# A change to a kernel

A Trainium2 kernel in Tile. Each change is traced through the code before it is run; then its result is given, and at the end why.

## The inputs

From the reference program:

~~~python
D_MODEL = 1024
BATCH = 1
SEQ = 256
DEPTH = 2
GRID_W = 64
CTX_LEN = 256
EPS = 1e-6
CONV_WIDTH = 512
CONV_K = 3
DA_HEADS = 4
DA_HEAD_DIM = 64
DA_V_DIM = 2 * DA_HEAD_DIM
DA_WIDTH = DA_HEADS * DA_V_DIM
EVEN_IN = 3 * CONV_WIDTH + 3 * DA_WIDTH
EVEN_MIX = CONV_WIDTH + DA_WIDTH
Q_BLOCK = 128
ROPE_BASE = 10000.0
LRU_WIDTH = 1024
LRU_BLOCKS = 8
LRU_BLOCK = LRU_WIDTH // LRU_BLOCKS
LRU_CONV_K = 4
LRU_C = 8.0
N_GROUPS = 4
EXPERTS_PER_GROUP = 4
N_EXPERTS = N_GROUPS * EXPERTS_PER_GROUP
D_EXPERT = 512
TOP_K = 2
N_EVEN = (DEPTH + 1) // 2
N_ODD = DEPTH // 2
kernel_name = "hybrid_conv_diffattn_rglru_hmoe_dit"
~~~

The reference program's inputs, by name, type and shape:

~~~text
x: float32 [1, 256, 1024]
c: float32 [1, 1024]
ctx: float32 [1, 256, 1024]
c_ctx: float32 [1024]
ada_w: float32 [2, 1024, 6144]
ada_b: float32 [2, 6144]
norm_mix: float32 [2, 1024]
norm_ffn: float32 [2, 1024]
ev_w_in: float32 [1, 1024, 3072]
ev_conv_w: float32 [1, 3, 512]
ev_conv_b: float32 [1, 512]
ev_q_norm: float32 [1, 64]
ev_k_norm: float32 [1, 64]
ev_lam_q1: float32 [1, 64]
ev_lam_k1: float32 [1, 64]
ev_lam_q2: float32 [1, 64]
ev_lam_k2: float32 [1, 64]
ev_sub_norm: float32 [1, 128]
ev_w_out: float32 [1, 1024, 1024]
od_w_in: float32 [1, 1024, 2048]
od_conv_w: float32 [1, 2, 4, 1024]
od_conv_b: float32 [1, 2, 1024]
od_w_a: float32 [1, 2, 8, 128, 128]
od_b_a: float32 [1, 2, 1024]
od_w_x: float32 [1, 2, 8, 128, 128]
od_b_x: float32 [1, 2, 1024]
od_lam: float32 [1, 2, 1024]
od_w_out: float32 [1, 1024, 1024]
moe_w_grp: float32 [2, 1024, 4]
moe_b_grp: float32 [2, 4]
moe_w_rt: float32 [2, 1024, 4, 4]
moe_b_rt: float32 [2, 4, 4]
moe_w_gate: float32 [2, 16, 1024, 512]
moe_w_up: float32 [2, 16, 1024, 512]
moe_w_down: float32 [2, 16, 512, 1024]
~~~

## The kernel

This version passes the check below. Parts that the changes do not touch are left out, as marked.

~~~python
import math
from collections import deque
from contextlib import ExitStack, nullcontext
import concourse.bass as bass
import concourse.tile as tile
from concourse import mybir
from concourse._compat import with_exitstack
F = mybir.dt.float32
R = mybir.dt.float32r
BF = mybir.dt.bfloat16
I32 = mybir.dt.int32
AF = mybir.ActivationFunctionType
ALU = mybir.AluOpType
AX = mybir.AxisListType.X
D = 1024
KD = 8
NT = 4
NU = 21
NP = 11
EPS = 1e-6
NE = 16
NL = 2
CAP0 = 128
CAP1 = 64
BIG = 4096
HEADS = 4
HD = 64
LAM0 = 0.8 - 0.6 * math.exp(-0.3 * 0)
@with_exitstack
def backbone(ctx: ExitStack, tc: tile.TileContext, a: dict, out: bass.AP):
    nc = tc.nc
    V, S, G, T = nc.vector, nc.scalar, nc.gpsimd, nc.tensor
    cst = ctx.enter_context(tc.tile_pool(name="cst", bufs=1))
    ps = ctx.enter_context(tc.tile_pool(name="ps", bufs=1, space=bass.MemoryType.PSUM))
    dr = ctx.enter_context(tc.tile_pool(name="dr", bufs=1, space=bass.MemoryType.DRAM))
    def view(t, shape, dt=F):
        n = math.prod(shape[1:])
        if dt != F:
            t = t.bitcast(dt)
        t = t[0:shape[0], 0:n]
        if len(shape) > 2:
            names = "abcd"[:len(shape) - 1]
            t = t.rearrange(f"p ({' '.join(names)}) -> p {' '.join(names)}", **dict(zip(names[1:], shape[2:])))
        return t
    class Ring:
        def __init__(self, pool, name, n, m):
            self.tiles = [pool.tile([128, m], F, name=f"{name}{i}") for i in range(n)]
            self.i = -1
        def next(self, shape, dt=F):
            self.i = (self.i + 1) % len(self.tiles)
            return view(self.tiles[self.i], shape, dt)
# ... lines 52 to 55 left out
    piece_turn = [0]
    def bank(shape, tag="a"):
        return (zs_ring if tag == "z" else as_ring).next(shape)
    def place(tag, n, shape, name, dt):
        m = n * 4 // mybir.dt.size(dt)
        return view(cst.tile([128, m], dt, name=name, tag=tag, bufs=1), shape)
    def piece(shape, name, dt=F):
        piece_turn[0] = (piece_turn[0] + 1) % NP
        return place(f"piece{piece_turn[0]}", 512, shape, name, dt)
    def unit(shape, name, dt=F):
        i = units.popleft()
        t = place(f"unit{i}", 2048, shape, name, dt)
        held[id(t)] = (t, i)
        return t
    def give(*vs):
        for v in vs:
            units.append(held.pop(id(v))[1])
    smalls = {}
    def small(shape, name, dt=F):
        key = (name, tuple(shape))
        if key not in smalls:
            smalls[key] = cst.tile(shape, dt, name=f"{name}_{len(smalls)}")
        return smalls[key]
# ... lines 79 to 81 left out
    def load_ahead(n=None):
        if n is not None:
            ahead[0] = n
        while todo and todo[0] and len(loaded) < ahead[0] and units:
            key, shape, src = todo.popleft()
            w = unit(shape, "w")
            nc.sync.dma_start(w, src)
            loaded.append((key, w))
    def resume(n):
        assert todo.popleft() is None
        load_ahead(n)
    def wtile(key):
        if not loaded:
            load_ahead(1)
        k, w = loaded.popleft()
        assert k == key, (k, key)
        load_ahead()
        return w
    def used(*ws):
        give(*ws)
        load_ahead()
    turn = [0]
    def lo_engine():
        turn[0] += 1
        return G if turn[0] % 6 == 0 else V
    def split(hi, lo, src, eng=None):
        S.activation(hi, src, AF.Copy)
        (eng or lo_engine()).tensor_sub(lo, src, hi.bitcast(F))
    def split_w(w):
        p = [unit(list(w.shape), "wsp", R) for _ in range(2)]
        c = w.shape[1] // 2
        for i in range(2):
            split(*[t[:, i * c:(i + 1) * c] for t in p], w[:, i * c:(i + 1) * c])
        used(w)
        return p
    final = [None]
    def mm3(o, l, r, start, stop):
        T.matmul(o, l[0], r[0], start=start, stop=False)
        T.matmul(o, l[0], r[1], start=False, stop=False)
        final[0] = T.matmul(o, l[1], r[0], start=False, stop=stop)
    def part(t, k):
        return [h[k // 4][:, k % 4] for h in t]
    def tokens_by(actT, key, nb):
        o = [bank([128, 512], "z") for _ in range(nb)]
        for k0 in range(0, KD, 4):
            p = split_w(wtile((*key, k0)))
            for kk in range(4):
                k = k0 + kk
                at = part(actT, k)
                for b in range(nb):
                    mm3(o[b], [t[:, b * 128:(b + 1) * 128] for t in at], [t[:, kk] for t in p], k == 0, k == KD - 1)
            give(*p)
        return o
    def split_cols(w, m, eng=None):
        p = unit([128, 2, KD, 128], "wsp", R)
        for k0 in (0, 4):
            split(p[:, 0, k0:k0 + 4], p[:, 1, k0:k0 + 4], w[:, k0:k0 + 4, m * 128:(m + 1) * 128], eng)
        return p
    def rows_by(actT, key, cols, between=lambda: None):
        w = wtile(key)
        o = None
        for m in range(2):
# ... lines 144 to 146 left out
            if m * cols % 512 == 0:
                o = bank([128, 512], "z")
            r = o[:, m * cols % 512:m * cols % 512 + cols]
            for k in range(KD):
                mm3(r, [p[:, i, k] for i in range(2)], [t[:, 0:cols] for t in part(actT, k)], k == 0, k == KD - 1)
                if k == 3:
                    between()
# ... lines 154 to 157 left out
    def evict(dst, src):
        evict_turn[0] += 1
        if evict_turn[0] % 2:
            S.activation(dst, src, AF.Copy)
        else:
            V.tensor_copy(dst, src)
    pi = piece([128, 128], "pi", I32)
    G.iota(pi, pattern=[[1, 128]], base=0, channel_multiplier=-1)
    ident = cst.tile([128, 128], F, name="ident")
    V.tensor_scalar(ident, pi, 0.0, None, op0=ALU.is_equal)
    before = cst.tile([128, 128], BF, name="before")
    V.tensor_scalar(before, pi, 0.0, None, op0=ALU.is_gt)
    ones_bf = cst.tile([128, 128], BF, name="ones_bf")
    V.memset(ones_bf, 1.0)
    io16 = cst.tile([128, 16], F, name="io16")
    G.iota(io16, pattern=[[1, 16]], base=0, channel_multiplier=0, allow_small_or_imprecise_dtypes=True)
    slot0 = cst.tile([128, 128], F, name="slot0")
    G.iota(slot0, pattern=[[1, 128]], base=0, channel_multiplier=0, allow_small_or_imprecise_dtypes=True)
    slot1 = cst.tile([128, 2, 64], F, name="slot1")
    G.iota(slot1, pattern=[[BIG, 2], [1, 64]], base=0, channel_multiplier=0, allow_small_or_imprecise_dtypes=True)
    fld = cst.tile([128, 2, NT, 3], F, name="fld")
    tok = cst.tile([128, NT], F, name="tok")
# ... lines 180 to 184 left out
    def load_x(s):
        n = ("x", "ctx")[s]
        xt[s] = unit([128, 2, D], "x" + n)
        nc.sync.dma_start(xt[s], a[n].rearrange("o (b p) d -> p (o b) d", p=128))
    def xb(b):
        return xt[b // 2][:, b % 2]
    cT = cst.tile([128, KD, 2], F, name="cT")
    nc.sync.dma_start(cT, a["cT"])
    normT = cst.tile([128, 2, KD], F, name="normT")
    nc.sync.dma_start(normT, a["normT"])
    def w_ada(l, g):
        todo.extend((("ada", l, g, k), [128, 2048], a["ada_w"][l, k * 128:(k + 1) * 128, g * 2048:(g + 1) * 2048])
                    for k in range(KD))
    def w_half(key, src):
        todo.extend(((*key, k0), [128, 4, 512], src[:, k0:k0 + 4]) for k0 in (0, 4))
    def w_rows(key, src):
        todo.append((key, [128, KD, 256], src))
    def w_first(l, es):
        for n in ("wg", "wu"):
            for k0 in (0, 4):
                todo.extend(((n, l, e, k0), [128, 4, 512], a[n][l, e][:, k0:k0 + 4]) for e in es)
    def w_second(l, es):
        for h in range(2):
            todo.extend((("wd", l, e, h), [128, 4, 512], a["wd"][l, e, h]) for e in es)
# ... lines 209 to 220 left out
    for e in range(NE):
        if e < NE - 1:
            w_first(0, [e + 1])
        w_second(0, [e])
    todo.append(None)
    for i in range(4):
        w_rows(("u", i), a["od_w_in"][4 + i])
        if i == 0:
            todo.extend((("wax", i), [128, 2, KD, 128], a["wax"][i]) for i in range(2))
    for i in range(4):
        w_rows(("y", i), a["od_w_in"][i])
    for k0 in (0, 4):
        todo.extend((("od_out", h, k0), [128, 4, 512], a["od_w_out"][h][:, k0:k0 + 4]) for h in range(2))
        if k0 == 0:
            w_ada(1, 2)
    w_first(1, [0, 1])
# ... lines 237 to 245 left out
    def constants():
        r = {}
        def load(n, shape, src, t=None):
            r[n] = cst.tile(shape, F, name=n) if t is None else view(t, shape)
            G.dma_start(r[n], src)
        def rows(n, m):
            return bass.AP(tensor=a[n].tensor, offset=a[n].offset, ap=[[0, 128], [1, m]])
# ... lines 253 to 263 left out
    sT = cst.tile([128, KD, 32], F, name="sT")
    V.memset(sT, 0.0)
    S.activation(sT[:, :, 0:2], cT, AF.Silu)
    mod, rows = {}, {}
    mods = deque(cst.tile([128, 512], F, name=f"mod{i}") for i in range(2))
    for t in mods:
        V.memset(t, 0.0)
    def ada(l, g, tag="z"):
        m = bank([128, 512], tag)
        r = mods[0]
        mods.rotate(-1)
        for s in range(2):
            G.dma_start(r[s::32], a["ada_b"][l, g * 2048:(g + 1) * 2048].rearrange("(j c) -> j c", j=4))
        if g == 2:
            gains = piece([64, 512], "gains")
            V.memset(gains, 0.0)
            for s in range(2):
                G.dma_start(gains[s::32], a["norm_ffn"][l].rearrange("(j c) -> j c", j=2))
        for k in range(KD):
            w = wtile(("ada", l, g, k))
            for j in range(4):
                T.matmul(m[32 * j:32 * j + 32], sT[:, k], w[:, j * 512:(j + 1) * 512],
                         start=(k == 0), stop=(k == KD - 1), tile_position=(0, 32 * j))
            used(w)
            if k < KD - 1:
                yield
        V.tensor_add(r, m, r)
        if g == 2:
            V.scalar_tensor_tensor(r[0:64], r[0:64], 1.0, gains, op0=ALU.add, op1=ALU.mult)
        mod[l, g] = r
        if g:
            rows[l, g] = dr.tile([2, 4, 512], F, name=f"rows{l}{g}")
            for s in range(2):
                nc.sync.dma_start(rows[l, g][s], r[s::32])
        yield
    def run(steps):
        for _ in steps:
            pass
    def mixer_scales(l):
        p = bank([128, 4, 128])
        for c in range(4):
            T.transpose(p[:, c], mod[l, 0][:, c * 128:(c + 1) * 128], ident)
        A = cst.tile([128, 2, KD], F, name=f"A{l}")
        B = cst.tile([128, 2, KD], F, name=f"B{l}")
        for s in range(2):
            for h in range(2):
                V.tensor_copy(B[:, s, 4 * h:4 * h + 4], p[:, :, 32 * h + s])
                V.scalar_tensor_tensor(A[:, s, 4 * h:4 * h + 4], p[:, :, 64 + 32 * h + s], 1.0,
                                       normT[:, l, 4 * h:4 * h + 4], op0=ALU.add, op1=ALU.mult)
        return A, B
    def row_tile(t, l, v, s):
        src = rows[l, v // 2][s, 2 * (v % 2):2 * (v % 2) + 2]
        nc.sync.dma_start(t, bass.AP(tensor=src.tensor, offset=src.offset, ap=[[0, 128], [1, D]]))
    def gate_rows(l, v, ns):
        t = unit([128, 2, D], "gates")
        for s in range(ns):
            row_tile(t[:, s], l, v, s)
        return t
    warmed = small([128, 1], "warmed")
    def warm(f, after=None):
        with tc.issue_after(after.ins) if after is not None else nullcontext():
            S.activation(warmed, ident[:, 0:1], f)
    def rsqrt(dst, ss, n, shape, tag=""):
        v = small(shape, "rs_v" + tag)
        V.tensor_scalar(v, ss, 1.0 / n, EPS, op0=ALU.mult, op1=ALU.add)
        y = small(shape, "rs_y" + tag)
        S.activation(y, v, AF.Sqrt)
        V.reciprocal(y, y)
        t = small(shape, "rs_t" + tag)
        V.tensor_mul(t, y, y)
        V.tensor_mul(t, t, v)
        V.tensor_scalar(t, t, -0.5, 1.5, op0=ALU.mult, op1=ALU.add)
        V.tensor_mul(dst, y, t)
    def normed_T(l, ready=lambda s: None):
        if l == 0:
            tiles = [[unit([128, 4, 512], "hT", R) for _ in range(2)] for _ in range(2)]
            hT = [[[t[:, :, s * 256:(s + 1) * 256] for t in h] for h in tiles] for s in range(2)]
        else:
            tiles = [[unit([128, KD, 256], "hT", R) for _ in range(2)] for _ in range(2)]
            hT = [[[t[:, 0:4], t[:, 4:8]] for t in pair] for pair in tiles]
        ss = small([128, NT], "ss")
        AB = None
        for s in range(2):
            ready(s)
            for b in (2 * s, 2 * s + 1):
                S.activation(piece([128, D], "sq", BF), xb(b), AF.Square, accum_out=ss[:, b:b + 1])
            r = small([128, 2], f"rstd{s}")
            rsqrt(r, ss[:, 2 * s:2 * s + 2], float(D), [128, 2], f"x{s}")
            xn = unit([128, 2, D], "xn")
            for b in range(2):
                V.tensor_scalar(xn[:, b], xb(2 * s + b), r[:, b:b + 1], None, op0=ALU.mult)
            if l == 0 or s == 1:
                give(xt[s])
            if AB is None:
                AB = mixer_scales(l)
            for k in range(0, KD, 2):
                p = bank([128, 2, 256])
                for i in range(2):
                    for b in range(2):
                        T.transpose(p[:, i, b * 128:(b + 1) * 128], xn[:, b, (k + i) * 128:(k + i + 1) * 128], ident)
                h = piece([128, 2, 256], "hk")
                A, B = [[t[:, s, k + i:k + i + 1] for i in range(2)] for t in AB]
                V.tensor_scalar(h[:, 0], p[:, 0], A[0], B[0], op0=ALU.mult, op1=ALU.add)
                S.activation(h[:, 1], p[:, 1], AF.Identity, scale=A[1], bias=B[1])
                split(*[t[k // 4][:, k % 4:k % 4 + 2] for t in hT[s]], h)
            give(xn)
        return tiles if l == 0 else (tiles, hT)
    def add_gated(b, h, y, g):
        hs = slice(h * 512, (h + 1) * 512)
        t = piece([128, 512], "gy")
        V.tensor_mul(t, y, g[:, hs])
        V.tensor_add(xb(b)[:, hs], xb(b)[:, hs], t)
    def out_proj(mixT, key, nb, gates):
        for h in range(2):
            ws = [split_w(wtile((key, h, k0))) for k0 in (0, 4)]
            for b in range(nb):
                y = bank([128, 512], "z")
                for k in range(KD):
                    mm3(y, [t[:, b * 128:(b + 1) * 128] for t in part(mixT, k)],
                        [t[:, k % 4] for t in ws[k // 4]], k == 0, k == KD - 1)
                add_gated(b, h, y, gates[:, b // 2])
            give(*ws[0], *ws[1])
    def even_mixer():
        lam = small([128, 4], "lam")
        pr = small([128, HD], "lpr")
        for i in range(2):
            V.scalar_tensor_tensor(pr, lamv[:, 2 * i], 1.0, lamv[:, 2 * i + 1], op0=ALU.mult, op1=ALU.mult,
                                   accum_out=lam[:, i:i + 1])
        S.activation(lam[:, 0:2], lam[:, 0:2], AF.Exp)
        V.tensor_sub(lam[:, 2:3], lam[:, 0:1], lam[:, 1:2])
        V.tensor_scalar(lam[:, 3:4], lam[:, 2:3], LAM0, -1.0, op0=ALU.add, op1=ALU.mult)
# ... lines 395 to 404 left out
        def heads(t, banks):
# ... lines 406 to 414 left out
            for b in range(NT):
# ... lines 416 to 418 left out
                if b < 2:
# ... lines 420 to 424 left out
                    V.tensor_add(t1, t1, t2.rearrange("p g i d -> p g (i d)"))
                else:
                    G.tensor_mul(t1, rw, qkg[:, t:t + 1].to_broadcast([128, 8, HD]))
                V.tensor_mul(rw, t1, rb)
            return raw
        def headsT(raw):
            tT = unit([128, HEADS, 512], "qT")
            for h in range(HEADS):
                p = bank([128, 512])
                for b in range(NT):
                    T.transpose(p[:, b * 128:(b + 1) * 128], raw[:, b, h * 128:(h + 1) * 128], ident)
                evict(tT[:, h], p)
            give(raw)
            return tT
# ... lines 439 to 448 left out
        def scores(h, b):
            nk = 512 if b < 2 else 256
            k0 = 512 - nk
            e = [piece([128, 512], "e") for _ in range(2)]
            mx = small([128, 8], f"mx{(h * NT + b) % 4}")
            sp = [bank([128, 512]) for _ in range(2)]
            for m in range(2):
                T.matmul(sp[m][:, 0:nk], qT[64 * m:64 * m + 64, h, b * 128:(b + 1) * 128],
                         kT[64 * m:64 * m + 64, h, k0:512], start=True, stop=True)
            for m in range(2):
                V.tensor_reduce(mx[:, m:m + 1], sp[m][:, 0:nk], axis=AX, op=ALU.max)
            V.tensor_scalar(mx[:, 2:4], mx[:, 0:2], -1.0 / 8.0, None, op0=ALU.mult)
            for m in range(2):
                S.activation(e[m][:, 0:nk], sp[m][:, 0:nk], AF.Exp, bias=mx[:, 2 + m:3 + m], scale=1.0 / 8.0,
                             accum_out=mx[:, 4 + m:5 + m])
            V.reciprocal(mx[:, 6:8], mx[:, 4:6])
            V.scalar_tensor_tensor(mx[:, 7:8], mx[:, 7:8], lam[:, 3:4], mx[:, 4:5], op0=ALU.mult, op1=ALU.mult)
            V.scalar_tensor_tensor(e[0][:, 0:nk], e[1][:, 0:nk], mx[:, 7:8], e[0][:, 0:nk], op0=ALU.mult, op1=ALU.add)
            return h, b, nk, e[0], mx, sp
        def values(st):
            h, b, nk, e, mx, (p, o) = st
            k0 = 512 - nk
            for c in range(nk // 128):
                T.transpose(p[:, c * 128:(c + 1) * 128], e[:, c * 128:(c + 1) * 128], ident)
            wT = piece([128, 512], "wT")
            S.activation(wT[:, 0:nk], p[:, 0:nk], AF.Copy)
            for c in range(nk // 128):
                T.matmul(o[:, 0:128], wT[:, c * 128:(c + 1) * 128], v[:, k0 // 128 + c, h * 128:(h + 1) * 128],
                         start=(c == 0), stop=(c == nk // 128 - 1))
            V.tensor_scalar(ob[:, b, h * 128:(h + 1) * 128], o[:, 0:128], mx[:, 6:7], None, op0=ALU.mult)
        def attention():
            st = None
            for h in range(HEADS):
                for b in range(NT):
                    nx = scores(h, b)
                    if st is not None:
                        values(st)
                    st = nx
                    yield
            values(st)
            yield
        att = attention()
        it = (o for i in range(6) for o in rows_by(hT, ("conv", i), 512, lambda: next(att, None)))
        for m in range(4):
            o = next(it)
# ... lines 494 to 505 left out
            if m in (1, 2):
                run(ada(0, m))
        next(it, None)
        run(ada(1, 0))
        run(att)
        give(*hT[0], *hT[1], qT, kT, v)
        mixT = [[unit([128, 4, 512], "mixT", R) for _ in range(2)] for _ in range(2)]
        for m in range(4):
            split(*part(mixT, m), outa[:, m])
        ss = small([128, NT, 4], "oss")
        for b in range(NT):
# ... lines 517 to 524 left out
        for h in range(HEADS):
            p = bank([128, 512])
            for b in range(NT):
                T.transpose(p[:, b * 128:(b + 1) * 128], ob[:, b, h * 128:(h + 1) * 128], ident)
            hi, lo = part(mixT, 4 + h)
            S.activation(hi, p, AF.Copy, scale=gs)
            V.scalar_tensor_tensor(lo, p, gs, hi.bitcast(F), op0=ALU.mult, op1=ALU.subtract)
        give(outa, ob)
        return mixT
    def moe_rows(l, ns):
        AB = []
        for s in range(ns):
            t = unit([128, 2, D], "AB")
            row_tile(t[:, 0], l, 4, s)
            row_tile(t[:, 1], l, 3, s)
            AB.append(t)
        return AB
    def moe_norm(l, nb, AB, fill=lambda: None):
        h2, ts = [], []
        lg = small([128, nb, 20], "lg")
        ss = small([128, NT], "ss2")
        def norm(b):
            if b % 2 == 0:
                ts.append(unit([128, 2, D], "h2"))
            j = piece([128, D], "sq", BF)
            S.activation(j, xb(b), AF.Square, accum_out=ss[:, b:b + 1])
            r = small([128, 1], f"rstd{b}")
            rsqrt(r, ss[:, b:b + 1], float(D), [128, 1], f"m{b}")
            h = ts[b // 2][:, b % 2]
            V.scalar_tensor_tensor(h, xb(b), r, AB[b // 2][:, 0], op0=ALU.mult, op1=ALU.mult)
            V.tensor_add(h, h, AB[b // 2][:, 1])
            h2.append(h)
        def logits(b):
            lp = bank([128, 20])
            for c0 in (0, 4):
                p = bank([128, 4, 128])
                for c in range(4):
                    T.transpose(p[:, c], h2[b][:, (c0 + c) * 128:(c0 + c + 1) * 128], ident)
                hT = piece([128, 4, 128], "h2T")
                evict(hT, p)
                for c in range(4):
                    T.matmul(lp, hT[:, c], wr[:, l, c0 + c], start=(c0 + c == 0), stop=(c0 + c == KD - 1))
            V.tensor_add(lg[:, b], lp, br[:, l])
# ... lines 568 to 575 left out
    def first_max(e, nb, oh, f, tag):
        m = small([128, nb], "fm_m" + tag)
        V.tensor_reduce(m, e, axis=AX, op=ALU.max)
        V.tensor_tensor(oh, e, m[:, :, None].to_broadcast([128, nb, 4]), op=ALU.is_lt)
        io4 = io16[:, None, 0:4].to_broadcast([128, nb, 4])
        V.scalar_tensor_tensor(oh, oh, 64.0, io4, op0=ALU.mult, op1=ALU.add)
        V.tensor_reduce(f, oh, axis=AX, op=ALU.min)
        V.tensor_tensor(oh, io4, f[:, :, None].to_broadcast([128, nb, 4]), op=ALU.is_equal)
        return m
    def route(nb, lg, cap):
        goh = small([128, nb, 4], "goh")
        gf = small([128, nb], "gf")
        gm = first_max(lg[:, :, 0:4], nb, goh, gf, "g")
        gx = small([128, nb, 4], "gx")
        V.tensor_tensor(gx, lg[:, :, 0:4], gm[:, :, None].to_broadcast([128, nb, 4]), op=ALU.subtract)
        S.activation(gx, gx, AF.Exp)
        psel = small([128, nb], "psel")
        V.tensor_reduce(psel, gx, axis=AX, op=ALU.add)
        V.reciprocal(psel, psel)
        es = small([128, nb, 4], "es")
        et = small([128, nb, 4, 4], "et")
        V.tensor_mul(et, lg[:, :, 4:20].rearrange("p b (g e) -> p b e g", g=4),
                     goh[:, :, None, :].to_broadcast([128, nb, 4, 4]))
        V.tensor_reduce(es, et, axis=AX, op=ALU.add)
        eoh = small([128, 2, nb, 4], "eoh")
        ef = small([128, 2, nb], "ef")
        m1 = first_max(es, nb, eoh[:, 0], ef[:, 0], "a")
        e2 = small([128, nb, 4], "e2")
        V.scalar_tensor_tensor(e2, eoh[:, 0], -1e30, es, op0=ALU.mult, op1=ALU.add)
        m2 = first_max(e2, nb, eoh[:, 1], ef[:, 1], "b")
        oh = small([128, 2, nb, 16], "oh")
        for i in range(2):
            V.tensor_mul(oh[:, i].rearrange("p b (g e) -> p b g e", g=4),
                         goh[:, :, :, None].to_broadcast([128, nb, 4, 4]),
                         eoh[:, i, :, None, :].to_broadcast([128, nb, 4, 4]))
        Mb = small([128, nb, 16], "Mb", BF)
        V.tensor_add(Mb, oh[:, 0], oh[:, 1])
        pp = bank([128, nb + 1, 16])
        for b in range(nb + 1):
            for c in range(min(b + 1, nb)):
                T.matmul(pp[:, b], before if c == b else ones_bf, Mb[:, c], start=(c == 0), stop=(c == min(b, nb - 1)))
        pos = small([128, 2, nb], "pos")
        tmp = small([128, 2, nb, 16], "rtmp")
        V.tensor_mul(tmp, oh, pp[:, None, 0:nb].to_broadcast([128, 2, nb, 16]))
        V.tensor_reduce(pos, tmp, axis=AX, op=ALU.add)
        w = small([128, 2, nb], "wsel")
        d = small([128, nb], "wd")
        V.tensor_sub(d, m2, m1)
        S.activation(d, d, AF.Exp)
        dn = small([128, nb], "wdn")
        V.tensor_scalar(dn, d, 1.0, None, op0=ALU.add)
        V.reciprocal(dn, dn)
        V.tensor_mul(w[:, 0], dn, psel)
        V.tensor_mul(w[:, 1], w[:, 0], d)
        key = small([128, 2, nb], "key")
        V.scalar_tensor_tensor(key, gf[:, None].to_broadcast([128, 2, nb]), 4.0, ef, op0=ALU.mult, op1=ALU.add)
        V.scalar_tensor_tensor(key, key, float(BIG), pos, op0=ALU.mult, op1=ALU.add)
        mc = small([128, 1], "mc")
        V.tensor_reduce(mc, pp[:, nb], axis=AX, op=ALU.max)
        over = small([128, 4], "over")
        V.tensor_scalar(over, slot0[:, 0:4], 128.0, float(cap), op0=ALU.mult, op1=ALU.add)
        V.tensor_scalar(over, over, mc, None, op0=ALU.is_lt)
        nr = small([128, 1], "nr")
        V.tensor_reduce(nr, over, axis=AX, op=ALU.add)
        nri = small([128, 1], "nri", I32)
        V.tensor_copy(nri, nr)
        return oh, pos, key, w, nri
    def put_parts(dst, p):
        if isinstance(dst, tuple):
            S.activation(dst[0], p, AF.Copy)
            V.tensor_sub(dst[1], p, dst[0].bitcast(F))
        else:
            evict(dst, p)
    def sliced(dst, c):
        return tuple(d[:, c] for d in dst) if isinstance(dst, tuple) else dst[:, c]
    def transposed(dst, src, nk):
        n = min(nk, 4)
        for c0 in range(0, nk, n):
            p = bank([128, n, 128])
            for c in range(n):
                T.transpose(p[:, c], src[:, (c0 + c) * 128:(c0 + c + 1) * 128], ident)
            put_parts(sliced(dst, slice(c0, c0 + n)), p)
        return dst
    def slots_by(actT, srcs, nk, done=used):
        o = bank([128, 512])
        n = 128 // len(srcs)
        for k0 in range(0, nk, 4):
            ws = [get(k0) for get in srcs]
            for k in range(4):
                for i, w in enumerate(ws):
                    T.matmul(o[i * n:(i + 1) * n], actT[:, k0 + k, i * n:(i + 1) * n], w[:, k],
                             start=(k0 + k == 0), stop=(k0 + k == nk - 1))
            done(*ws)
        return o
    silu = [None]
    def act_of(gp, up, gate=None):
        s = piece([128, 512], "silu")
        silu[0] = S.activation(s, gp, AF.Silu)
        t = piece([128, 512], "act")
        if gate is None:
            V.tensor_mul(t, up, s)
        else:
            V.scalar_tensor_tensor(t, up, gate, s, op0=ALU.mult, op1=ALU.mult)
        return t
    def down(t, y, srcs, done=used):
        actT = transposed(piece([128, 4, 128], "actT"), t, 4)
        for h in range(2):
            evict(y[:, h * 512:(h + 1) * 512], slots_by(actT, [s[h] for s in srcs], 4, done))
    def wget(n, l, e):
        return lambda k0: wtile((n, l, e, k0))
    def dget(l, e):
        return [lambda k0, h=h: wtile(("wd", l, e, h)) for h in range(2)]
    def slots_of(key, w, nb, target, off):
        Sl = piece([128, nb, 128], "Sl")
        Sw = piece([128, nb, 128], "Sw")
        ts = piece([128, 4, 128], "St")
        for b in range(nb):
            t = ts[:, b]
            V.tensor_scalar(Sl[:, b], target, key[:, 0, b:b + 1], off, op0=ALU.subtract, op1=ALU.is_equal)
            V.tensor_scalar(t, target, key[:, 1, b:b + 1], off, op0=ALU.subtract, op1=ALU.is_equal)
            V.tensor_scalar(Sw[:, b], Sl[:, b], w[:, 0, b:b + 1], None, op0=ALU.mult)
            V.scalar_tensor_tensor(Sw[:, b], t, w[:, 1, b:b + 1], Sw[:, b], op0=ALU.mult, op1=ALU.add)
            V.tensor_add(Sl[:, b], Sl[:, b], t)
        return Sl, Sw
    def gather_slots(hgT, h2, Sl):
        for c0 in range(0, KD, 4):
            p = bank([128, 4, 128])
            for c in range(4):
                k = c0 + c
                for b, h in enumerate(h2):
                    T.matmul(p[:, c], h[:, k * 128:(k + 1) * 128], Sl[:, b], start=(b == 0), stop=(b == len(h2) - 1))
            put_parts(sliced(hgT, slice(c0, c0 + 4)), p)
    def spill_rounds(l, cap, h2, key, w, nri, hy, buf, z=None):
        n = nc.values_load(nri[0:1, 0:1], min_val=0, max_val=4, skip_runtime_bounds_check_because="a sum of four compares")
        nb = len(h2)
        def keep(*ws):
            pass
        with tc.If(n > 0):
            more = unit([128, 2, D], "buf")
            buf = [view(t.rearrange("p a b -> p (a b)"), [128, 4, 512]) for t in (buf, more)]
            gates = gate_rows(l, 5, nb // 2)
            hgT, y = hy[:, 0].rearrange("p (k n) -> p k n", k=KD), hy[:, 1]
            turn = [0]
            if z is not None:
                V.memset(y, 0.0)
                for b in range(2 * NT):
                    G.dma_start(z[b * 128:(b + 1) * 128], y)
            cur = small([128, 128], "cur")
            V.tensor_scalar(cur, slot0, float(cap), None, op0=ALU.add)
            with tc.For_i(0, n, 1):
                with tc.For_i(0, NE, 1) as e:
                    def dyn(src):
                        def get(k0):
                            turn[0] += 1
                            t = buf[turn[0] % 2]
                            nc.sync.dma_start(t, src.rearrange("o p k f -> (o p) k f")[:, k0:k0 + 4])
                            return t
                        return get
                    Sl, Sw = slots_of(key, w, nb, cur, 0.0)
                    SwT = transposed(piece([128, nb, 128], "SwT"), Sw.rearrange("p b n -> p (b n)"), nb)
                    gather_slots(hgT, h2, Sl)
                    t = act_of(*[slots_by(hgT, [dyn(a[m][l, bass.ds(e, 1)])], KD, keep) for m in ("wg", "wu")])
                    down(t, y, [[dyn(a["wd"][l, bass.ds(e, 1), h]) for h in range(2)]], keep)
                    for b in range(nb):
                        for h in range(2):
                            o = bank([128, 512])
                            T.matmul(o, SwT[:, b], y[:, h * 512:(h + 1) * 512], start=True, stop=True)
                            add_gated(b, h, o, gates[:, b // 2])
                    V.tensor_scalar(cur, cur, float(BIG), None, op0=ALU.add)
                V.tensor_scalar(cur, cur, 128.0 - NE * BIG, None, op0=ALU.add)
            give(more, gates)
    def moe0(AB):
        steps = ada(1, 1)
        h2, ts, lg = moe_norm(0, NT, AB, lambda: [next(steps, None) for _ in range(2)])
        load_ahead(12)
        h2d = dr.tile([NT * 128, D], F, name="h2d")
# ... lines 752 to 758 left out
        V.tensor_mul(of, oh.rearrange("p i b e -> p (i b) e")[:, :, :, None].to_broadcast([128, 2 * NT, NE, 3]),
                     fld.rearrange("p i b f -> p (i b) f")[:, :, None, :].to_broadcast([128, 2 * NT, NE, 3]))
        tp = bank([128, NE, 3])
        for i in range(2):
            at = piece([128, NT, 128], "at")
# ... lines 764 to 775 left out
        z = dr.tile([2 * NT * 128, D], F, name="z")
# ... lines 777 to 779 left out
        def put(e, i):
            st = G.indirect_dma_start(
                out=z, out_offset=bass.IndirectOffsetOnAxis(ap=tid[:, e, 1:2], axis=0),
                in_=ys[:, i], in_offset=None, bounds_check=2 * NT * 128 - 1, oob_is_err=False)
            for q in puts:
                tc.declare_no_dep(st.ins, q.ins, reason="rows of other tokens")
            puts.append(st)
        def fetch(e):
            G.indirect_dma_start(out=hg[:, e % 2], out_offset=None, in_=h2d,
                                 in_offset=bass.IndirectOffsetOnAxis(ap=tid[:, e, 0:1], axis=0),
                                 bounds_check=NT * 128 - 1, oob_is_err=False)
# ... lines 791 to 796 left out
        def first(e):
            hgT = unit([128, 2, KD, 128], "hgT", R)
            parts = (hgT[:, 0], hgT[:, 1])
            if e == 0:
                gather_slots(parts, h2, own)
                give(*ts)
            else:
                transposed(parts, hg[:, e % 2], KD)
            hT = [[hgT[:, i, 0:4], hgT[:, i, 4:8]] for i in range(2)]
            o = [tokens_by(hT, (n, 0, e), 1)[0] for n in ("wg", "wu")]
            give(hgT)
            return act_of(*o, tg[:, e:e + 1])
        def second(e, t):
            at = (piece([128, 4, 128], "actT", R), piece([128, 4, 128], "actT", R))
            transposed(at, t, 4)
            for h in range(2):
                p = split_w(wtile(("wd", 0, e, h)))
                o = bank([128, 512])
                for k in range(4):
                    mm3(o, [a[:, k] for a in at], [a[:, k] for a in p], k == 0, k == 3)
                give(*p)
                hs = slice(h * 512, (h + 1) * 512)
                if e < NE - NL:
                    evict(ys[:, e % 2, hs], o)
                else:
                    y = yl[e - NE + NL]
                    put_parts((y[:, 0, hs], y[:, 1, hs]), o)
# ... lines 824 to 831 left out
        for e in range(NE):
            t2 = first(e + 1) if e + 1 < NE else None
            if e < NE - 3:
                fetch(e + 3)
# ... lines 836 to 839 left out
            if e == NE - NL - 1:
                yl = [unit([128, 2, D], "yl", R) for _ in range(NL)]
        warm(AF.Sqrt, silu[0])
        give(hg, ys)
        gates = gate_rows(0, 5, 2)
        own = unit([128, NL, NT, 128], "own", R)
        for j in range(NL):
            for b in range(NT):
                V.tensor_scalar(own[:, j, b], slot0, last[:, j, b:b + 1], None, op0=ALU.is_equal)
        zt = z.rearrange("(i b p) d -> i b p d", i=2, p=128)
        for b in range(NT):
            zb = unit([128, 2, D], "zb")
            for i in range(2):
                nc.sync.dma_start(zb[:, i], zt[i, b])
            G.tensor_add(zb[:, 0], zb[:, 0], zb[:, 1])
            V.tensor_mul(zb[:, 0], zb[:, 0], gates[:, b // 2])
            V.tensor_add(xb(b), xb(b), zb[:, 0])
            give(zb)
        resume(1)
        def ready(s):
            for b in (2 * s, 2 * s + 1):
                for h in range(2):
                    p = bank([128, 512], "az"[s])
                    for n in range(2 * NL):
                        T.matmul(p, own[:, n // 2, b], yl[n // 2][:, n % 2, h * 512:(h + 1) * 512],
                                 start=(n == 0), stop=(n == 2 * NL - 1))
                    add_gated(b, h, p, gates[:, s])
            if s == 1:
                give(gates, own, *yl)
        return ready
    def moe1(AB):
        nb = 2
        load_ahead(13)
        h2, ts, lg = moe_norm(1, nb, AB)
        oh, pos, key, w, nri = route(nb, lg, CAP1)
        ys = unit([128, 2, D], "ys")
        hgTs = unit([128, 2, D], "hgT")
        spill_rounds(1, CAP1, h2, key, w, nri, ys, hgTs)
        warm(AF.Silu)
        hgTs = hgTs.rearrange("p i (k n) -> p i k n", k=KD)
        acc = [[bank([128, 512], "z") for _ in range(2)] for _ in range(nb)]
        def first(pr):
            e = 2 * pr
            Sl, Sw = slots_of(key, w, nb, slot1.rearrange("p a b -> p (a b)"), -float(e * BIG))
            hgT = hgTs[:, pr % 2]
            gather_slots(hgT, h2, Sl)
            SwT = transposed(piece([128, nb, 128], "SwT"), Sw.rearrange("p b n -> p (b n)"), nb)
            return SwT, act_of(*[slots_by(hgT, [wget(n, 1, e + i) for i in range(2)], KD) for n in ("wg", "wu")])
        def second(pr, st):
            e = 2 * pr
            SwT, t = st
            y = ys[:, pr % 2]
            down(t, y, [dget(1, e + i) for i in range(2)])
            for b in range(nb):
                for h in range(2):
                    T.matmul(acc[b][h], SwT[:, b], y[:, h * 512:(h + 1) * 512], start=(pr == 0), stop=(pr == 7))
        st = first(0)
        for pr in range(NE // 2):
            st2 = first(pr + 1) if pr < 7 else None
            second(pr, st)
            st = st2
        gates = gate_rows(1, 5, 1)
        for b in range(nb):
            for h in range(2):
                add_gated(b, h, acc[b][h], gates[:, 0])
    def decay_rates():
        cl = cst.tile([128, 2, KD, 4], F, name="cl")
        lam = ocw[:, :, :, 7]
        t0, t1, t2, t3 = (cl[:, :, :, i] for i in range(4))
        V.tensor_scalar(t0, lam, -1.0, 0.0, op0=ALU.mult, op1=ALU.max)
        V.tensor_scalar(t1, lam, 0.0, 2.0, op0=ALU.min, op1=ALU.mult)
        V.tensor_sub(t1, t1, lam)
        S.activation(t1, t1, AF.Exp)
        V.tensor_scalar(t2, t1, 2.0, None, op0=ALU.add)
        t4 = small([128, 2, KD], "sp4")
# ... lines 915 to 923 left out
        V.scalar_tensor_tensor(t0, t3, 2.0, t0, op0=ALU.mult, op1=ALU.add)
        V.tensor_scalar(t1, t0, -8.0, None, op0=ALU.mult)
        V.tensor_scalar(t2, t0, 8.0, None, op0=ALU.mult)
        return cl
    def odd_mixer(ready):
        cl = decay_rates()
        w = wtile(("u", 0))
        wz = [split_cols(w, m, G) for m in range(2)]
        give(w)
# ... lines 933 to 936 left out
        items = [(way, d) for way in range(2) for d in range(2)]
        us, st, H = {}, {}, {}
        last = []
        def table(*args, **kw):
            with tc.issue_after(last.pop().ins) if last else nullcontext():
                last.append(S.activation(*args, **kw))
        def z(i):
            if i % 2 == 0:
                us[i // 2] = unit([128, 2, 2, 2, 256], "u")
            u = us[i // 2][:, i % 2]
            if i == 0:
                ps = wz
            else:
                w = wtile(("u", i))
                ps = [split_cols(w, m) for m in range(2)]
                used(w)
            o = [bank([128, 2, 256], "z") for _ in range(2)]
            for m, s in ((0, 0), (1, 0), (0, 1), (1, 1)) if i == 0 else ((0, 0), (0, 1), (1, 0), (1, 1)):
                for k in range(KD):
                    mm3(o[m][:, s], [ps[m][:, n, k] for n in range(2)], part(hT[s], k), k == 0, k == KD - 1)
                if s == 1:
                    give(ps[m])
                    V.tensor_copy(u[:, m, 1], o[m][:, 0])
                    S.activation(u[:, m, 0], o[m][:, 1], AF.Copy)
        def conv(i):
            uc = unit([128, 4, 512], "uc")
            for n, (way, d) in enumerate(items):
                f = 2 * i + d
                c = uc[:, n].rearrange("p (s n) -> p s n", s=2)
                src = us[i // 2][:, i % 2, d]
                if way:
                    src = src[:, :, ::-1]
                for j in range(4):
                    tap = ocw[:, way, f, (j if way else 3 - j):(j if way else 3 - j) + 1]
                    if j == 0:
                        G.tensor_scalar(c, src, tap, ocw[:, way, f, 4:5], op0=ALU.mult, op1=ALU.add)
                    else:
                        V.scalar_tensor_tensor(c[:, :, j:256], src[:, :, 0:256 - j], tap, c[:, :, j:256],
                                               op0=ALU.mult, op1=ALU.add)
            if i % 2:
                give(us[i // 2])
            st[i] = [uc]
        def gate(i):
            uc = st[i][0]
            rr = unit([128, 4, 512], "rr")
            st[i].append(rr)
            for n, (way, d) in enumerate(items):
                f = 2 * i + d
                ii = piece([128, 512], "ii")
                for g, (dst, bi) in enumerate(((rr[:, n], 5), (ii, 6))):
                    p = bank([128, 512])
                    T.matmul(p, wax[g][:, way, f], uc[:, n], start=True, stop=True)
                    table(dst, p, AF.Sigmoid, bias=ocw[:, way, f, bi:bi + 1])
                G.tensor_mul(uc[:, n], uc[:, n], ii)
        def scan(pair, between=lambda: None):
            each = [(i, n, way, 2 * i + d) for i in pair for n, (way, d) in enumerate(items)]
            for i in pair:
                st[i].append(unit([128, 4, 512], "b"))
            for i, n, way, f in each:
                uc, rr, b = st[i]
                table(b[:, n], rr[:, n], AF.Tanh, scale=cl[:, way, f, 2:3])
            between()
            for i, n, way, f in each:
                uc, rr, b = st[i]
                table(rr[:, n], rr[:, n], AF.Exp, scale=cl[:, way, f, 1:2])
                e2 = piece([128, 512], "e2")
                (V if n % 2 else G).tensor_mul(e2, rr[:, n], rr[:, n])
                V.scalar_tensor_tensor(b[:, n], e2, 1.0, b[:, n], op0=ALU.add, op1=ALU.mult)
            h0 = {}
            for i, n, way, f in each:
                uc, rr, b = st[i]
                table(b[:, n], b[:, n], AF.Sqrt)
                V.tensor_mul(uc[:, n], uc[:, n], b[:, n])
                h = piece([128, 512], "hs")
                V.tensor_tensor_scan(h, rr[:, n], uc[:, n], 0.0, op0=ALU.mult, op1=ALU.add)
                if way == 0:
                    h0[f] = h
                else:
                    H[f] = b[:, f % 2, 0:256]
                    V.tensor_add(H[f], h0[f][:, 256:512], h[:, 256:512][:, ::-1])
            for i in pair:
                give(*st[i][0 if i else 1:2])
        ys = []
        def yrows(i):
            ys.extend(rows_by(hT[0], ("y", i), 256))
        def gelu(fs):
            for f in fs:
                table(gy[:, f], ys[f], AF.Gelu_apprx_tanh)
        z(0)
        wax.extend(wtile(("wax", i)) for i in range(2))
        conv(0)
        z(1)
        conv(1)
        gate(0)
        z(2)
        gate(1)
        conv(2)
        scan((0, 1))
        z(3)
        give(*tiles[1])
        gate(2)
        conv(3)
        gate(3)
        give(*wax)
        for i in range(4):
            yrows(i)
        give(*tiles[0])
        load_ahead(5)
        gy = st[0][0].rearrange("p a (b n) -> p (a b) n", n=256)
        scan((2, 3), lambda: gelu(range(4)))
        gelu(range(4, 8))
        warm(AF.Sqrt, last[-1])
        ws0 = [split_w(wtile(("od_out", h, 0))) for h in range(2)]
        run(ada(1, 2, "a"))
        g1 = gate_rows(1, 2, 1)
        AB = moe_rows(1, 1)
        mixp = [unit([128, 2, 4, 256], "mixT", R) for _ in range(2)]
        mixT = [[t[:, i] for i in range(2)] for t in mixp]
        for d in range(KD):
            V.tensor_mul(gy[:, d], gy[:, d], H[d])
            split(*part(mixT, d), gy[:, d])
        give(st[0][0], *[st[i][2] for i in range(4)])
        load_ahead(9)
        y = [[bank([128, 512], "z") for _ in range(2)] for _ in range(2)]
        for k0 in (0, 4):
            for h in range(2):
                ws = split_w(wtile(("od_out", h, k0))) if k0 else ws0[h]
                for k in range(k0, k0 + 4):
                    for b in range(2):
                        mm3(y[b][h], [t[:, b * 128:(b + 1) * 128] for t in part(mixT, k)],
                            [t[:, k % 4] for t in ws], k == 0, k == KD - 1)
                give(*ws)
        give(*mixp)
        for b in range(2):
            for h in range(2):
                add_gated(b, h, y[b][h], g1[:, 0])
        give(g1)
        return AB
    steps = ada(0, 0)
    run(steps)
    consts = constants()
    rope, lamv, qkg, subT = (consts[n] for n in ("rope", "lamv", "qkg", "subT"))
    ecw, ocw, wr, br = (consts[n] for n in ("ecw", "ocw", "wr", "br"))
    mixT = even_mixer()
    load_ahead(6)
    for s in range(2):
        load_x(s)
    g1 = gate_rows(0, 2, 2)
    AB = moe_rows(0, 2)
    out_proj(mixT, "ev_out", NT, g1)
    give(*mixT[0], *mixT[1], g1)
    ready = moe0(AB)
    moe1(odd_mixer(ready))
    nc.sync.dma_start(out.rearrange("o (b p) d -> p (o b) d", p=128), xt[0])
_OUTS = [((1, 256, 1024), "float32")]
def _layout(i):
    import numpy as np
    def kp(w):
        *lead, n, f = w.shape
        w = w.reshape(*lead, n // 128, 128, f)
        return np.swapaxes(w, -3, -2)
    def halves(w):
        w = kp(w)
        return np.moveaxis(w.reshape(*w.shape[:-1], 2, 512), -2, -4)
    def vec(v):
        v = v.reshape(*v.shape[:-1], v.shape[-1] // 128, 128)
        return np.moveaxis(v, -1, 0)
    w_in = i["ev_w_in"][0]
    qkv = kp(np.stack([w_in[:, 1536 + 512 * t:2048 + 512 * t] for t in range(3)]))
    conv = np.concatenate([w_in[:, 512 * t + 128 * m:512 * t + 128 * m + 128] for m in range(4) for t in (2, 1, 0)], 1)
    conv = kp(np.stack(np.split(conv, 6, 1)))
    n = 256
    inv = np.float32(10000.0) ** (-np.arange(16, dtype=np.float32) / np.float32(16))
# ... lines 1110 to 1118 left out
    return {
# ... lines 1120 to 1132 left out
        "ev_w_out": halves(i["ev_w_out"][0]),
        "od_w_in": kp(np.stack(np.split(od_in, 8, 1))),
        "wax": np.stack([i["od_w_a"][0], i["od_w_x"][0]]).transpose(0, 3, 1, 2, 4),
        "od_w_out": halves(i["od_w_out"][0]),
        "wg": kp(i["moe_w_gate"]), "wu": kp(i["moe_w_up"]), "wd": halves(i["moe_w_down"]),
    }
def kernel(**inputs):
# ... lines 1140 to 1146 left out
    for name, v in _layout({k: _np.asarray(v) for k, v in inputs.items()}).items():
        v = _np.ascontiguousarray(v)
        arrays[f"in_{name}_dram"] = v
        args[name] = nc.dram_tensor(f"in_{name}_dram", v.shape, _mybir.dt.from_np(v.dtype), kind="ExternalInput").ap()
    shape, dtype = _OUTS[0]
    out = nc.dram_tensor("out_0_dram", shape, _mybir.dt.from_np(_np.dtype(dtype)), kind="ExternalOutput").ap()
    with _tile.TileContext(nc) as tc:
        backbone(tc, args, out)
    r = _run(nc, [arrays], core_ids=[0])
    return r.results[0]["out_0_dram"]
~~~

## The check

Each version is built for the chip and then run in the instruction-level simulator with its race detector on. The run must end, and the outputs must be finite and agree with the reference within bounds. A version can fail by a data race, a semaphore race, a deadlock, NaN or inf, wrong values, a read of memory that it has not written, or a refusal by the build. The simulator fills memory that was never written with NaN and refuses most reads of bytes that still belong to an earlier tile. Tile gives a tile its slot at its first write; tiles of one tag take their slots in the order in which the code first writes them, while other ready work may be reordered; a deadlock over slots is found when the kernel is built. The race detector takes semaphore waits and drains, with what follows from them, as order. Queue order serves between TensorE's matmuls and transposes, except in the row-tile case below; on another engine it does not order a compute instruction's write after an earlier compute instruction's read, whatever the distance. It also counts as data races, when nothing orders them, two engines on one PSUM bank and 32-partition quadrant, reads included; two matmuls from different row tiles of one tiling mode into one bank and quadrant; and two Pool instructions in which different Q7 cores both read or both write the same 16 partitions, the cores being counted from each operand's start partition. A wait on an engine's compute instruction covers its earlier compute instructions. Most reads of SBUF or PSUM bytes last written under another tensor's name are refused, padding included.

## Change 1, to the kernel above

~~~diff
--- before.py
+++ after.py
@@ -320,8 +320,8 @@
             row_tile(t[:, s], l, v, s)
         return t
     warmed = small([128, 1], "warmed")
-    def warm(f, after=None):
-        with tc.issue_after(after.ins) if after is not None else nullcontext():
+    def warm(f, after):
+        with tc.issue_after(after.ins):
             S.activation(warmed, ident[:, 0:1], f)
     def rsqrt(dst, ss, n, shape, tag=""):
         v = small(shape, "rs_v" + tag)
@@ -621,7 +621,7 @@
         w = small([128, 2, nb], "wsel")
         d = small([128, nb], "wd")
         V.tensor_sub(d, m2, m1)
-        S.activation(d, d, AF.Exp)
+        warm(AF.Silu, S.activation(d, d, AF.Exp))
         dn = small([128, nb], "wdn")
         V.tensor_scalar(dn, d, 1.0, None, op0=ALU.add)
         V.reciprocal(dn, dn)
@@ -875,7 +875,6 @@
         ys = unit([128, 2, D], "ys")
         hgTs = unit([128, 2, D], "hgT")
         spill_rounds(1, CAP1, h2, key, w, nri, ys, hgTs)
-        warm(AF.Silu)
         hgTs = hgTs.rearrange("p i (k n) -> p i k n", k=KD)
         acc = [[bank([128, 512], "z") for _ in range(2)] for _ in range(nb)]
         def first(pr):
@@ -988,10 +987,11 @@
                     T.matmul(p, wax[g][:, way, f], uc[:, n], start=True, stop=True)
                     table(dst, p, AF.Sigmoid, bias=ocw[:, way, f, bi:bi + 1])
                 G.tensor_mul(uc[:, n], uc[:, n], ii)
+        def factors(pair):
+            for i in pair:
+                st[i].append(unit([128, 4, 512], "b"))
         def scan(pair, between=lambda: None):
             each = [(i, n, way, 2 * i + d) for i in pair for n, (way, d) in enumerate(items)]
-            for i in pair:
-                st[i].append(unit([128, 4, 512], "b"))
             for i, n, way, f in each:
                 uc, rr, b = st[i]
                 table(b[:, n], rr[:, n], AF.Tanh, scale=cl[:, way, f, 2:3])
@@ -1031,11 +1031,13 @@
         z(2)
         gate(1)
         conv(2)
+        factors((0, 1))
         scan((0, 1))
         z(3)
         give(*tiles[1])
         gate(2)
         conv(3)
+        factors((2, 3))
         gate(3)
         give(*wax)
         for i in range(4):
@@ -1043,29 +1045,31 @@
         give(*tiles[0])
         load_ahead(5)
         gy = st[0][0].rearrange("p a (b n) -> p (a b) n", n=256)
-        scan((2, 3), lambda: gelu(range(4)))
-        gelu(range(4, 8))
+        y = [[bank([128, 512]) for _ in range(2)] for _ in range(2)]
+        mixp = [unit([128, 2, 4, 256], "mixT", R) for _ in range(2)]
+        mixT = [[t[:, i] for i in range(2)] for t in mixp]
+        def mix(fs):
+            gelu(fs)
+            for d in fs:
+                V.tensor_mul(gy[:, d], gy[:, d], H[d])
+                split(*part(mixT, d), gy[:, d])
+        def outs(k0, order):
+            ws = [split_w(wtile(("od_out", h, k0))) for h in range(2)]
+            for h, b in order:
+                for k in range(k0, k0 + 4):
+                    mm3(y[b][h], [t[:, b * 128:(b + 1) * 128] for t in part(mixT, k)],
+                        [t[:, k % 4] for t in ws[h]], k == 0, k == KD - 1)
+            give(*ws[0], *ws[1])
+        scan((2, 3), lambda: mix(range(4)))
+        outs(0, ((0, 0), (0, 1), (1, 0), (1, 1)))
+        mix(range(4, 8))
+        give(st[0][0], *[st[i][2] for i in range(4)])
         warm(AF.Sqrt, last[-1])
-        ws0 = [split_w(wtile(("od_out", h, 0))) for h in range(2)]
-        run(ada(1, 2, "a"))
+        run(ada(1, 2))
         g1 = gate_rows(1, 2, 1)
         AB = moe_rows(1, 1)
-        mixp = [unit([128, 2, 4, 256], "mixT", R) for _ in range(2)]
-        mixT = [[t[:, i] for i in range(2)] for t in mixp]
-        for d in range(KD):
-            V.tensor_mul(gy[:, d], gy[:, d], H[d])
-            split(*part(mixT, d), gy[:, d])
-        give(st[0][0], *[st[i][2] for i in range(4)])
         load_ahead(9)
-        y = [[bank([128, 512], "z") for _ in range(2)] for _ in range(2)]
-        for k0 in (0, 4):
-            for h in range(2):
-                ws = split_w(wtile(("od_out", h, k0))) if k0 else ws0[h]
-                for k in range(k0, k0 + 4):
-                    for b in range(2):
-                        mm3(y[b][h], [t[:, b * 128:(b + 1) * 128] for t in part(mixT, k)],
-                            [t[:, k % 4] for t in ws], k == 0, k == KD - 1)
-                give(*ws)
+        outs(4, ((0, 0), (1, 0), (0, 1), (1, 1)))
         give(*mixp)
         for b in range(2):
             for h in range(2):
~~~

### Trace

1. The hunks, in order.
 - `warm(f, after)`: `after` becomes mandatory. It touches the small tile `warmed`.
 - `route`: `warm(AF.Silu, S.activation(d, d, AF.Exp))` replaces the bare Exp. It touches `d` and `warmed`.
 - `moe1`: the bare `warm(AF.Silu)` after `spill_rounds` is removed.
 - `factors(pair)` is new and holds the two lines that appended unit `b` to `st[i]`. `scan` loses them.
 - Calls: `factors((0, 1))` goes before `scan((0, 1))`, and `factors((2, 3))` goes between `conv(3)` and `gate(3)`.
 - Tail: `y` takes four tag "a" banks, `mixp` is taken earlier, `mix` and `outs` are new, `ada(1, 2)` returns to tag "z", and `outs(4, ...)` closes the sums.

2. `warm`. The printed callers are `warm(AF.Sqrt, silu[0])`, `warm(AF.Sqrt, last[-1])` and the new one in `route`. All pass two arguments. `silu[0]` is set by `act_of`, and `last[-1]` by `table`. Parts of `moe0` and `odd_mixer` are left out, so an unseen one-argument call cannot be excluded, and none is assumed. `S.activation` returns an object whose `.ins` the old `table` already uses.

3. `route`. Does the dummy Silu disturb `d`? It reads `ident[:, 0:1]`, written at the start, and writes only `warmed`. The following `V.tensor_scalar(dn, d, 1.0, ...)` reads `d` from the Exp. Both activations are on ScalarE, a strict FIFO queue by the Trainium skill's TensorE page, and Tile adds the waits for the shared `warmed`. In `moe1` the warm now comes before `tc.If`, so it is outside the conditional block. Nothing read depends on it.

4. Weight order. `todo` holds, after the `y` rows, `("od_out", 0, 0)`, `("od_out", 1, 0)`, the eight `ada(1, 2)` pieces, then `("od_out", 0, 4)` and `("od_out", 1, 4)`. The new code consumes `outs(0)` with h=0,1, then `run(ada(1, 2))`, then `outs(4)` with h=0,1. The `assert k == key` in `wtile` holds for each.

5. PSUM. Do the four "a" banks of `y` stay untouched while open? The ring sizes are in left-out lines, but `scores` takes two "a" banks while the previous block's two are still to be used by `values`, so four are needed there. Tag "z" needs four for `acc`. Eight banks in all make 4 and 4.
 Between taking `y` and `add_gated`, the calls are `unit`, `scan`, `mix`, `outs`, `give`, `warm`, `ada(1, 2)` on "z", `gate_rows`, `moe_rows` and `load_ahead`. None takes an "a" bank.
 The `ys` rows sit in four "z" banks (256 columns, two per bank). The last read is `gelu` in `mix(range(4, 8))`, traced before `ada` takes a "z" bank. Each `y[b][h]` starts with `k == 0` in `outs(0)` and continues at k=4 in its own bank, so no other `first_mm` clears it.

6. `mix` and `H`. `mix(range(4))` runs as `between` of `scan((2, 3))`. `H[0..3]` come from `scan((0, 1))` with f = 2i+d for i=0,1, so they exist. `gy` is `st[0][0]`, kept because `give(*st[i][0 if i else 1:2])` for i=0 gives back only index 1. `mix(range(4, 8))` comes after `scan((2, 3))` has set `H[4..7]`. The order is consistent.

7. `factors` for the first pair. `conv(0)` sets `st[0] = [uc]`, and `gate(0)` runs `st[i].append(rr)`, giving `[uc, rr]`. `conv(1)` and `gate(1)` do the same for `st[1]`. Then `factors((0, 1))` appends `b`: `[uc, rr, b]` for both. The unpacking `uc, rr, b = st[i]` in `scan` is right for i=0,1.

8. `factors` for the second pair. Is the list order the same for i=2 and i=3? The calls are `gate(2)`, `conv(3)`, `factors((2, 3))`, `gate(3)`.
 - `st[2]`: `conv(2)` gives `[uc]`, `gate(2)` gives `[uc, rr]`, `factors` gives `[uc, rr, b]`. Right.
 - `st[3]`: `conv(3)` gives `[uc]`, `factors` gives `[uc, b]`, and only then `gate(3)` appends its sigmoid tile: `[uc, b, rr]`.
 `gate` writes through its local `rr`, so the sigmoid values go into the tile now at index 2. The tile at index 1, made by `unit([128, 4, 512], "b")`, has had no writer.

9. Effect in `scan((2, 3))`. `each` has eight entries, four for i=2 and four for i=3. The first loop runs `table(b[:, n], rr[:, n], AF.Tanh, ...)`.
 - i=2, n=0: reads the real gate tile and writes the factor tile. Sound.
 - i=3, n=0: the name `rr` is the unwritten factor tile, and `b` is the gate tile. The Tanh reads a tile with no earlier write, and its output destroys the sigmoid values.
 - i=3, n=3: the same.
 The first write to that tile is the Exp in the next loop, `table(rr[:, n], rr[:, n], AF.Exp, ...)`, which also reads it. No memset or DMA writes it in between: `unit` only calls `place`, which only calls `cst.tile`. The slot is a reused `unit{i}` tag, so the bytes either belong to an earlier tile or were never written under this name.

10. Could an earlier stop come first, by `units` running empty? At `factors((2, 3))` the holders are `xt[0]` 1, `tiles[0]` 2, `wax` 2, `st[0]` 2, `st[1]` 1, `st[2]` 2, `st[3]` 1 and three loaded weights: 14 of `NU = 21`, then 16 with the two `b` and 17 after `gate(3)`. After `load_ahead(5)` and `mixp` the sum is nine `st` units, `xt[0]`, five loaded and two: 17. In `outs(0)`, after `scan` gives four back, the count stays below 21. `popleft` does not fail.

11. Weighing. Steps 2 to 7 and 10 leave no fault in the printed lines. Step 8 shows `st[3]` in the order `[uc, b, rr]`, and step 9 shows its consequence on every schedule: the Tanh for i=3 reads a tile that nothing has written. The wrong decay values that would follow come after that read, so they rank below it. Whether the read is refused at build time or in the simulator, it is a read of unwritten memory. The forecast is a failure of that kind.

Verdict before the run: it reads memory that it has not written, or goes out of bounds (chance of passing: 3 in 100).

### Result

The version read memory that it had not written, or went out of bounds.

~~~text
RuntimeError: Attempt to read data for sbuf tensor b_5939 (id: 820) accessed memory that's potentially conflicting with
  - w_5103 (line 61, id: 742)
~~~

## Trying a fix

Step 8 found it. The message's `b_5939` is a factor tile, read while the bytes still belong to the weight tile `w_5103` of the reused unit. `st[3]` has it at index 1, ahead of the gate tile. The repair appends `b` after `gate(3)` has appended `rr`, as `factors((0, 1))` does.

~~~diff
--- before.py
+++ after.py
@@ -1038,6 +1038,6 @@
         gate(2)
         conv(3)
+        gate(3)
         factors((2, 3))
-        gate(3)
         give(*wax)
         for i in range(4):
~~~

With the swap `st[3]` is `[uc, rr, b]`, so the Tanh reads sigmoid values and writes the factor tile, and the closing `give` returns `uc` and `rr` while `H` keeps `b`. The unit count after both calls is 17 of 21. The remaining risk is a fault this one hid: the four held "a" banks, the earlier `mixp`, or a left-out one-argument `warm`. None shows in the printed lines, so a pass is likely. Chance of passing: 89 in 100.

The patched version passed the check.

The pass confirms that the swap cures the fault and that no second one stood behind it in this check; the patched version was not run on a chip. It adds no wait of its own and keeps every part of the change, giving up only the place of the second `factors` call ahead of `gate(3)`. Keeping the tiles of `st[i]` by name instead of by position would also mend it (not run), but only if the unpacking in `scan`, its closing `give` and the later `st[i][2]` all change, since each of them goes by position. The count of 17 recounts right.

## Why change 1 failed

The rule that decides the case is stated with the check: most reads of SBUF or PSUM bytes last written under another tensor's name are refused. In the original kernel `scan` itself appended `b`, after both gates, so the positions always matched the unpacking. That the refused reader is the Tanh for i=3 is likely, from the code.

A chip would be harmed too (not run): by the code, the Tanh and Exp would take stale weight bytes and the Tanh would overwrite the sigmoid values.

The trace in hindsight. Steps 8 and 9 decided it, and they hold. The message settles the point that step 9 left open between unwritten and reused bytes: they were an earlier weight's.

The unit sums of step 10 recount to 14, 16, 17 and 17. Step 5 inferred four banks per tag, because the ring sizes stand in left-out lines, and step 2 left open an unseen one-argument `warm` call; the patched version keeps both pieces of code and passes.

To carry over. When an allocation that appends to a list is moved out of the function that unpacks the list by position, replay every append for each index at the new call site, the last index included.
